# A change to a kernel

A Trainium2 kernel in Tile. Each change is traced through the code before it is run; then its result is given, and at the end why.

## The inputs

From the reference program:

~~~python
D_MODEL = 1024
BATCH = 1
SEQ = 256
DEPTH = 1
ATTN_HEADS = 8
HEAD_DIM = 64
ATTN_WIDTH = ATTN_HEADS * HEAD_DIM
CONV_GROUPS = 8
CONV_CH = D_MODEL - ATTN_WIDTH
MIX_WIDTH = ATTN_WIDTH + CONV_CH
IN_COLS = 3 * ATTN_WIDTH + 2 * CONV_CH
CONV_KERNEL = 31
MOBA_BLOCK = 256
MOBA_TOPK = 3
Q_CHUNK = 128
NUM_BUCKETS = 32
MAX_DISTANCE = 128
D_FF = -(-8 * D_MODEL // (3 * 256)) * 256
RMS_EPS = 1e-6
LN_EPS = 1e-5
NEG_INF = -1e30
ATTN_SCALE = HEAD_DIM ** -0.5
kernel_name = 'hymba_moba_conformer_block'
_drawn_inputs = setup_inputs
def setup_inputs(seed: int = 0) -> dict:
    key = jax.random.key(seed)
    ks = jax.random.split(key, 16)
    f32 = jnp.float32
    nrm = lambda k, shape, scale: jax.random.normal(k, shape, f32) * scale
    return {
        'x': jax.random.normal(ks[0], (BATCH, SEQ, D_MODEL), f32),
        'mix_norm_g': 1.0 + nrm(ks[1], (DEPTH, D_MODEL), 0.02),
        'w_in': nrm(ks[2], (DEPTH, D_MODEL, IN_COLS), D_MODEL ** -0.5),
        'rel_bias': nrm(ks[3], (NUM_BUCKETS, ATTN_HEADS), 0.5),
        'conv_w': nrm(ks[4], (DEPTH, CONV_KERNEL, CONV_CH), CONV_KERNEL ** -0.5),
        'conv_b': nrm(ks[5], (DEPTH, CONV_CH), 0.02),
        'conv_ln_g': 1.0 + nrm(ks[6], (DEPTH, CONV_CH), 0.02),
        'conv_ln_b': nrm(ks[7], (DEPTH, CONV_CH), 0.02),
        'w_out': nrm(ks[8], (DEPTH, MIX_WIDTH, D_MODEL), MIX_WIDTH ** -0.5),
        'ffn_norm_g': 1.0 + nrm(ks[9], (DEPTH, D_MODEL), 0.02),
        'w_gate': nrm(ks[10], (DEPTH, D_MODEL, D_FF), D_MODEL ** -0.5),
        'w_up': nrm(ks[11], (DEPTH, D_MODEL, D_FF), D_MODEL ** -0.5),
        'w_down': nrm(ks[12], (DEPTH, D_FF, D_MODEL), D_FF ** -0.5),
        'final_norm_g': 1.0 + nrm(ks[13], (D_MODEL,), 0.02),
    }
def setup_inputs(seed=0):
    import zlib
    import numpy as np
    out = dict(_drawn_inputs(seed))
    spreads = {}
    factors = {'mix_norm_g': 4.926,
     'conv_b': 9.284,
     'conv_ln_g': 16.941,
     'conv_ln_b': 17.611,
     'ffn_norm_g': 4.177,
     'final_norm_g': 7.515}
    for name, (base, spread) in spreads.items():
        noise = np.random.default_rng([zlib.crc32(name.encode()), seed]).standard_normal(out[name].shape)
        drawn = base * np.exp(spread * noise) if base else spread * noise
        out[name] = __import__('jax').numpy.asarray(drawn.astype(out[name].dtype))
    for name, factor in factors.items():
        out[name] = (out[name] * factor).astype(out[name].dtype)
    return out
~~~

## The kernel

This version passes the check below.

~~~python
import math
from contextlib import ExitStack
import numpy as np
import concourse.bass as bass
import concourse.tile as tile
from concourse import mybir
from concourse._compat import with_exitstack
F32 = mybir.dt.float32
F32R = mybir.dt.float32r
AF = mybir.ActivationFunctionType
ALU = mybir.AluOpType
P = 128
S = 256
D = 1024
KD = D // P
H = 8
HD = 64
NB = 32
TAPS = 31
CC = 4
FF = 2816
NF = FF // P
FG = NF // 2
RMS_EPS = 1e-6
LN_EPS = 1e-5
MASK = 1e30
ZN = 384
HW = 1024
Q = 5
ONV = TAPS - 4 * Q
UW = S + 32
LOOK = 2
FINE = ("a0_0", "a0_4", "a1_0")
COPY_V = (("a0_0", 0), ("a0_0", 1))
WARM = 9
SHIFT = 16
MIX = 48
PROGRAM = """
ld.a1_0 a0.0 a0.1 a0.2 a0.3 pl ld.a1_1 a0.4 a0.5 a0.6 hb pz a0.7 ld.qk0
w.a1_0.0 w.a1_0.1 zs zd sq.0 sq.1 w.a1_0.2 cw.0.1 w.a1_0.3 sq.2 sq.3 sq.4 ld.qk1 a1.0 w.a1_1.0 sq.5 sq.6 sq.7 h.a1_1.1 h.qk0.0 h.qk0.1 a1.1 cw.0.0 rs rd
w.a1_1.1 w.qk0.0 bd ld.qk2 a1.2 rb glu.0 ud.0 w.qk0.1 ld.v0 us.0 a1.3 w.qk1.0 w.qk1.1 ca.0 glu.1 ud.1 ld.qk3 us.1
qk.0.0 qk.0.1 qo.0 h.qk2.0 h.qk2.1 ca.1 w.qk2.0 w.qk2.1 ct.0.1.3 qk.1.0 ct.0.3.4 ld.v1 qk.1.1 qo.1 h.v0.0 h.v0.1 ct.0.4.6 qk.2.0 sc.0 sc.1 t.0 t.1
c.0.0 ct.0.6.7 h.qk3.0 w.v0.0 n.0 n.1 c.0.1 w.v0.1 h.qk3.1 w.qk3.0 ct.0.7.8 ct.0.8.10 qk.2.1 qo.2 ld.o0 fl.0 fo.0 fl.1 fo.1 w.qk3.1 h.v1.0 ct.0.10.11 co.0 w.v1.0
v.0 ld.o1 qk.3.0 h.v1.1 w.v1.1 h.o0.0 ct.1.1.3 qk.3.1 qo.3 h.o0.1 w.o0.0 cw.1.0 cw.1.1 ct.1.3.5 v.1 sc.2 sc.3 t.2 t.3 ld.o2
c.1.0 ct.1.5.7 n.2 n.3 c.1.1 ct.1.7.9 ct.1.9.11 h.o1.0 co.1 l.1 v.2 v.3 fl.2 fl.3 vt w.o0.1 fo.2 fo.3 l.2 ld.o3 w.o1.0
pv.0 mo.0 pv.1 mo.1 l.6 pv.2 mo.2 pv.3 mo.3 l.3 w.o1.1 ld.g0 w.o2.0 w.o2.1 ld.u0 o.0 o.1 l.7 w.o3.0 o.2 h.o3.1 ld.g1 l.4 l.5 w.o3.1 w.g0.0 o.3 w.g0.1 o.4
f.0 f.1 g.0 f.2 g.1 f.3 g.2 f.4 g.3 f.5 g.4 f.6 g.5 f.7 g.6 g.7 w.u0.0 ld.u1 w.u0.1 ld.g2 hs.0 hs.1 hs.2 hs.3 hs.4 hs.5 hs.6 hs.7 w.g1.0 w.g1.1
"""
PV_G1, PV_G2, PV_CB, PV_LG, PV_LB, PV_T = 0, 8, 16, 20, 24, 28
PV_CW = PV_T + CC * ONV
PV_FOLD = PV_CW + 16 * Q
PV_N = PV_FOLD + 32
@with_exitstack
def block_kernel(ctx, tc, xT, w_in, w_out, w_gu, w_down, pvec, gfin, relb, hot, out):
    nc = tc.nc
    const = ctx.enter_context(tc.tile_pool(name="const", bufs=1))
    wts = ctx.enter_context(tc.tile_pool(name="wts", bufs=9))
    psum = ctx.enter_context(tc.tile_pool(name="psum", bufs=1, space=bass.MemoryType.PSUM))
    dram = ctx.enter_context(tc.tile_pool(name="dram", bufs=1, space=bass.MemoryType.DRAM))
    ph1 = ExitStack()
    w1 = ph1.enter_context(tc.tile_pool(name="w1", bufs=1))
    def mm(*args, **kw):
        return tc.keep_in_program_order(nc.tensor.matmul(*args, **kw))
    def turn(o, i):
        return tc.keep_in_program_order(nc.tensor.transpose(o, i, ident))
    class InOrder:
        def __init__(self, engine):
            self.engine = engine
        def __getattr__(self, name):
            f = getattr(self.engine, name)
            return lambda *a, **k: tc.keep_in_program_order(f(*a, **k))
    act, vec, pool, sync = (InOrder(e) for e in (nc.scalar, nc.vector, nc.gpsimd, nc.sync))
    def bank(i, name):
        return psum.tile([P, 512], F32, tag=f"b{i}", name=name)
    steps = [t.split(".") for t in PROGRAM.split()]
    places = {f"a1_{i}": (w_in, 4096 + 2048 * i) for i in range(2)}
    places.update({f"qk{i}": (w_in, 8192 + 2048 * i) for i in range(4)})
    places.update({f"v{i}": (w_in, 16384 + 2048 * i) for i in range(2)})
    places.update({f"o{i}": (w_out, 2048 * i) for i in range(4)})
    order = [(*places[t[1]], t[1]) for t in steps if t[0] == "ld" and t[1] in places]
    for g in range(FG + 2):
        if g < FG:
            order += [(w_gu, 4096 * g, f"g{g}"), (w_gu, 4096 * g + 2048, f"u{g}")]
        if g > 1:
            order += [(w_down, 2048 * (g - 2), f"d{g - 2}")]
    order.reverse()
    raws, parts = {}, {}
    low = wts.tile([P, 9 * HW + 128], F32R, name="wl", bufs=1)
    slot = iter(range(1000))
    def pieces(name):
        n = HW // 2 if name in FINE else HW
        return [(i, slice(j, j + n)) for i in range(2) for j in range(0, HW, n)]
    def load(src, lo, name):
        raws[name] = [wts.tile([P, HW], F32, tag="raw", name=f"raw_{name}_{i}", bufs=6) for i in range(2)]
        for i, c in pieces(name):
            n = c.stop - c.start
            sync.dma_start(raws[name][i][:, c], bass.AP(
                tensor=src.tensor, offset=src.offset + (lo + i * HW + c.start) * P, ap=[[n, P], [1, n]]))
            yield
    def fetch(name):
        assert order[-1][2] == name, name
        for _ in load(*order.pop()):
            pass
    def take(name):
        if name[0] in "gud" and name not in ("g0", "u0", "g1"):
            while order and len(raws) < 1 + LOOK:
                fetch(order[-1][2])
        return raws.pop(name)
    upper = {}
    def high(name, i):
        if i == 0:
            raw = take(name)
            upper[name] = []
            parts[name] = []
            for n in range(2):
                wh = wts.tile([P, HW], F32R, tag="wh", name=f"wh_{name}_{n}")
                lo = next(slot) % 9 * HW + (128 if name[0] in "gud" else 32)
                wl = low[:, lo : lo + HW]
                parts[name].append((wh, wl))
                upper[name] += [(raw[n], wh, wl, c) for m, c in pieces(name) if m == n]
        raw, wh, wl, c = upper[name][i]
        if (name, i) in COPY_V:
            vec.tensor_copy(wh[:, c], raw[:, c])
        else:
            act.copy(wh[:, c], raw[:, c])
        made.add((name, i))
    made = set()
    def split(name, i=None):
        for n in range(len(pieces(name))) if i is None else (i,):
            if (name, n) not in made:
                high(name, n)
            raw, wh, wl, c = upper[name][n]
            vec.tensor_sub(wl[:, c], raw[:, c], wh[:, c].bitcast(F32))
    def cut(name, c, n):
        return [w[:, c % HW : c % HW + n] for w in parts[name][c // HW]]
    def in_turns(w):
        return w.rearrange("p (h a) -> p a h", h=2)
    def mm3(o, name, c, uh, ul, start, stop):
        wh, wl = cut(name, c, P)
        mm(o, wh, uh, start=start, stop=False, skip_group_check=True)
        mm(o, wh, ul, start=False, stop=False, skip_group_check=True)
        return mm(o, wl, uh, start=False, stop=stop, skip_group_check=True)
    xs = const.tile([P, KD, S], F32, name="xs")
    us = const.tile([P, KD * 2 * S + SHIFT], F32R, name="us")
    u_x, u_h = (us[:, i : i + KD * 2 * S].rearrange("p (k n s) -> p k n s", k=KD, n=2) for i in (0, SHIFT))
    uh, ul = u_x[:, :, 0], u_x[:, :, 1]
    hh, hl = u_h[:, :, 0], u_h[:, :, 1]
    pv = const.tile([P, PV_N + 8], F32, name="pv")
    mhalf = const.tile([P, 8], F32, name="mhalf")
    ones = const.tile([P, P], F32, name="ones")
    ident = const.tile([P, P], F32, name="ident")
    warm = const.tile([P, 1], F32, name="warm")
    accx = w1.tile([P, S], F32, name="accx")
    rbt = w1.tile([2 * NB, 24], F32, name="rbt")
    rbr = w1.tile([2 * NB, H], F32R, name="rbr")
    hot_s = w1.tile([2 * NB, S], F32, name="hot_s", tag="lg", bufs=2)
    upad = [w1.tile([P, 2 * UW + 4], F32, name=f"upad{i}", tag="pts", bufs=4) for i in range(2)]
    ustk = []
    wstk = [w1.tile([P, 8 * Q, 32], F32, name=f"wstk{i}", tag="wstk", bufs=2) for i in range(2)]
    invc = w1.tile([P, P], F32, name="invc")
    vec.memset(warm, 0.0)
    act.dma_start(pv[:, 0:PV_T], pvec[:, 0:PV_T])
    act.activation(warm, warm, AF.Sigmoid)
    first = [load(w_in, 2048 * i, f"a0_{4 * i}") for i in range(2)]
    for k in range(KD):
        next(first[k // 4])
        sync.dma_start(xs[:, k], xT[k])
    sync.dma_start(hot_s, hot)
    sync.dma_start(rbt[:, 0:H], bass.AP(tensor=relb.tensor, offset=relb.offset, ap=[[0, 2], [H, NB], [1, H]]))
    pool.memset(ones, 1.0)
    wm = bank(4, "wm")
    for i in range(WARM):
        mm(wm[:, 0:P], ones, ones, start=i == 0, stop=i == WARM - 1)
    pool.memset(ident, 0.0)
    pool.affine_select(out=ident, in_=ident, compare_op=ALU.not_equal, fill=1.0, base=0,
                       pattern=[[-1, P]], channel_multiplier=1)
    pool.memset(mhalf, -0.5)
    for t in upad:
        pool.memset(t[:, 0 : TAPS - 1], 0.0)
        pool.memset(t[:, TAPS - 1 + S : UW + TAPS - 1], 0.0)
        pool.memset(t[:, UW + TAPS - 1 + S :], 0.0)
    pool.memset(invc, 1.0 / (CC * P))
    zs = w1.tile([H, ZN], F32, name="zs", tag="lg", bufs=2)
    pool.memset(zs, -MASK)
    def late_columns():
        sync.dma_start(pv[:, PV_T:PV_N], pvec[:, PV_T:])
    col = lambda lo, i: pv[:, lo + i : lo + i + 1]
    def conv_weights(half, j):
        n = 4 * Q
        fold, cw = pv[:, PV_FOLD:PV_N], pv[:, PV_CW + (2 * half + j) * n :]
        vec.tensor_tensor(
            wstk[half][:, j * n : j * n + n],
            bass.AP(tensor=fold.tensor, offset=fold.offset, ap=[fold.ap[0], [0, n], [1, 32]]),
            bass.AP(tensor=cw.tensor, offset=cw.offset, ap=[cw.ap[0], [1, n], [0, 32]]), op=ALU.mult)
    def rstd(acc, n, eps, name, b):
        ps = bank(b, f"ps_{name}")
        for t in range(2):
            mm(ps[:, t : t + 1], acc[:, t * P : (t + 1) * P], ones[:, 0:1], start=True, stop=True)
        ms = const.tile([P, 2], F32, name=f"ms_{name}")
        vec.tensor_scalar(ms, ps[:, 0:2], 1.0 / n, eps, op0=ALU.mult, op1=ALU.add)
        rc = const.tile([P, 2], F32, name=f"rc_{name}")
        pool.tensor_tensor(rc, ms, mhalf[:, 0:2], op=ALU.pow)
        return rc
    def diagonal(rc, name):
        dg = const.tile([P, S], F32, name=f"dg_{name}", tag="dg")
        for t in range(2):
            vec.tensor_scalar(dg[:, t * P : (t + 1) * P], ident, rc[:, t : t + 1], None, op0=ALU.mult)
        return dg
    def wide(dg, name, b):
        pb = bank(b, f"pb_{name}")
        mm(pb[:, :S], ones, dg, start=True, stop=True)
        return pb
    def sumsq(a, src, k, n):
        if k == 0:
            act.activation(a, src, AF.Square)
        else:
            sq = const.tile([P, S], F32, name=f"sq_{n}{k}", tag="sq", bufs=3)
            act.activation(sq, src, AF.Square)
            vec.tensor_add(a, a, sq)
    def upper_u(k, g):
        act.activation((hh if g == PV_G2 else uh)[:, k], xs[:, k], AF.Copy, scale=col(g, k))
    def lower_u(k, g):
        u, v = (hh, hl) if g == PV_G2 else (uh, ul)
        vec.scalar_tensor_tensor(v[:, k], xs[:, k], col(g, k), u[:, k].bitcast(F32), op0=ALU.mult, op1=ALU.subtract)
    cacc = w1.tile([P, CC, S], F32, name="cacc")
    csq = []
    cv = lambda c: cacc[:, c]
    cw = lambda c: csq[0][:, c]
    def conv_tap(c, n):
        u = upad[c // 2][:, c % 2 * UW + 4 * Q + n : c % 2 * UW + 4 * Q + n + S]
        w = col(PV_T, n * CC + c)
        if n == 0:
            act.activation(cv(c), u, AF.Identity, scale=w, bias=col(PV_CB, c))
        else:
            vec.scalar_tensor_tensor(cv(c), u, w, cv(c), op0=ALU.mult, op1=ALU.add)
    def conv_taps(half, lo, hi):
        for n in range(lo, hi):
            for j in range(2):
                conv_tap(2 * half + j, n)
    ud = [dram.tile([P, 2 * UW + 4], F32, name=f"ud{half}") for half in range(2)]
    def stack_out(half):
        pool.dma_start(ud[half], upad[half])
    def stack_in(half):
        row = 2 * UW + 4
        ustk.append(w1.tile([P, 4, 2 * UW], F32, name=f"ustk{half}", tag="stk", bufs=2))
        for r in range(4):
            sync.dma_start(ustk[half][32 * r : 32 * r + 32], bass.AP(
                tensor=ud[half].tensor, offset=ud[half].offset + r, ap=[[row, 32], [32 * row, 4], [1, 2 * UW]]))
    pc = {}
    def conv(half, j):
        if j == 0:
            pc[half] = bank(2 + half, f"pc{half}")
        for q in range(Q):
            for g in range(4):
                mm(pc[half][32 * g : 32 * g + 32, j * S : (j + 1) * S], wstk[half][:, (4 * j + g) * Q + q],
                   ustk[half][:, g, j * UW + 4 * q : j * UW + 4 * q + S],
                   start=j == 0 and q == 0, stop=q == Q - 1, skip_group_check=True)
    def conv_out(half):
        for j in range(2):
            c = 2 * half + j
            vec.tensor_add(cv(c), pc[half][:, j * S : (j + 1) * S], cv(c))
        vec.tensor_add(s4[:, half], cv(2 * half), cv(2 * half + 1))
    pa, pg = [], []
    def a_mm(half, k, name, c):
        late = half == 0 and k < 2
        for n, j in [(n, j) for n in range(3) for j in range(4)] if late else [(n, j) for j in range(4) for n in range(3)]:
            o = (pa if j < 2 else pg)[half][:, (j % 2) * S : (j % 2 + 1) * S]
            w, u = cut(name, c + j * P, P)[n == 2], (ul if n == 1 else uh)[:, k]
            mm(o, w, u, start=k == 0 and n == 0 and j % 2 == 0, stop=k == KD - 1 and n == 2, skip_group_check=True)
    def glu(half):
        t = [w1.tile([P, 2, S], F32, name=f"gl{2 * half + j}", tag="q", bufs=4) for j in range(2)]
        part = lambda p, j: p[half][:, j * S : (j + 1) * S]
        pad = lambda j: upad[half][:, j * UW + TAPS - 1 : j * UW + TAPS - 1 + S]
        for j in range(2):
            vec.tensor_mul(t[j][:, 0], part(pg, j), rb)
            act.activation(t[j][:, 0], t[j][:, 0], AF.Sigmoid)
        for j in range(2):
            vec.tensor_mul(t[j][:, 1], part(pa, j), rb)
            vec.tensor_mul(pad(j), t[j][:, 1], t[j][:, 0])
        if half == 1:
            act.activation(warm, t[1][:, 0, 0:1], AF.Exp)
    for half in range(2):
        pa.append(bank(2 * half, f"pa{half}"))
        pg.append(bank(2 * half + 1, f"pg{half}"))
    xn = {}
    def scale_x():
        xn["c"] = rstd(accx, D, RMS_EPS, "x", 5)
    def scale_diagonal():
        xn["d"] = diagonal(xn["c"], "x")
    rb = w1.tile([P, S], F32, name="rb")
    def row_scale():
        pb = wide(xn["d"], "x", 7)
        act.copy(rb, pb[:, :S])
    zd = dram.tile([H, ZN], F32, name="zd")
    bias = w1.tile([P, H, S], F32, name="bias")
    def a1(i):
        for k in range(2 * i, 2 * i + 2):
            a_mm(1, k, f"a1_{i // 2}", k % 4 * 512)
    pzs = []
    def bias_parts():
        pzs.append(const.tile([2 * NB, S], F32R, name="hot_r", tag="sq", bufs=3))
        vec.tensor_copy(pzs[0], hot_s)
        vec.tensor_copy(rbr, rbt[:, 0:H])
        low = slice(NB, 2 * NB)
        vec.tensor_sub(rbr[low], rbt[low, 0:H], rbr[low].bitcast(F32))
    def bias_mm():
        pzs.append(bank(6, "pz"))
        mm(pzs[1][0:H, 0:S], rbr, pzs[0], start=True, stop=True)
    def bias_copy():
        vec.tensor_copy(zs[:, P - 1 : P - 1 + S], pzs[1][0:H, 0:S])
    def bias_out():
        pool.dma_start(zd, zs)
    def bias_in():
        sync.dma_start(bias, bass.AP(tensor=zd.tensor, offset=zd.offset, ap=[[1, P], [ZN, H], [1, S]]))
    mix = []
    vt = w1.tile([P, 2, 512], F32, name="vt")
    pts = {}
    sm = w1.tile([P, 4, 2, 2], F32, name="sm")
    rs = w1.tile([P, 4, 2, 2], F32, name="rs")
    pqk, qs, ks, pss, prb, pst = {}, {}, {}, {}, {}, {}
    TILES = ((0, slice(0, P), slice(0, P)), (1, slice(P, 3 * P), slice(0, 2 * P)))
    def qk_mm(hp, j):
        if j == 0:
            pqk[hp] = bank(4 + hp % 2, f"pqk{hp}")
        for k in range(KD):
            mm3(pqk[hp][:, j * S : (j + 1) * S], f"qk{hp}", k * S + j * P, uh[:, k], ul[:, k], k == 0, k == KD - 1)
    def qk_out(hp):
        qk = w1.tile([P, 2, S], F32, name=f"qk{hp}", tag="q", bufs=4)
        two = bass.AP(tensor=rb.tensor, offset=rb.offset, ap=[rb.ap[0], [0, 2], rb.ap[1]])
        vec.tensor_mul(qk, pqk[hp].rearrange("p (j s) -> p j s", j=2), two)
        qs[hp], ks[hp] = qk[:, 0], qk[:, 1]
    def score(hp):
        for e in range(2):
            pss[hp, e] = bank(((6, 7), (0, 1), (4, 6), (7, 5))[hp][e], f"ps{hp}{e}")
        for t, cols, keys in TILES:
            for e in range(2):
                r = slice(e * HD, (e + 1) * HD)
                mm(pss[hp, e][:, cols], qs[hp][r, t * P : (t + 1) * P], ks[hp][r, keys], start=True, stop=True)
    def logits(hp):
        for e in range(2):
            h, ps = 2 * hp + e, pss[hp, e]
            lg = w1.tile([P, 3 * P], F32, name=f"lg{h}", tag="lg", bufs=2)
            mn = w1.tile([P, 2], F32, name=f"mn{h}", tag="mn", bufs=4)
            for t, cols, bc in TILES:
                vec.tensor_tensor_reduce(
                    out=lg[:, cols], in0=ps[:, cols], in1=bias[:, h, bc][:, ::-1], scale=-(HD ** -0.5), scalar=3e38,
                    op0=ALU.add, op1=ALU.min, accum_out=mn[:, t : t + 1])
            pr = prb[hp, e] = w1.tile([P, 3 * P], F32, name=f"p{h}", tag="p", bufs=4)
            for t, cols, bc in TILES:
                act.activation(pr[:, cols], lg[:, cols], AF.Exp, bias=mn[:, t : t + 1], scale=-1.0,
                               accum_out=sm[:, hp, e, t : t + 1])
    def normed(hp):
        for e in range(2):
            vec.reciprocal(rs[:, hp, e], sm[:, hp, e])
            for t, cols, bc in TILES:
                p = prb[hp, e][:, cols]
                act.activation(p, p, AF.Copy, scale=rs[:, hp, e, t : t + 1])
    def flip(hp):
        for e in range(2):
            pt = pst[hp, e] = bank(((6, 7), (3, 5), (4, 6), (7, 5))[hp][e], f"pt{hp}{e}")
            for i in range(3):
                turn(pt[:, i * P : (i + 1) * P], prb[hp, e][:, i * P : (i + 1) * P])
    def flip_out(hp):
        pts[hp] = w1.tile([P, 2, 3 * P], F32, name=f"pts{hp}", tag="pts", bufs=4)
        for e in range(2):
            act.copy(pts[hp][:, e], pst[hp, e][:, 0 : 3 * P])
    pvt = []
    def v_mm(i):
        if i == 0:
            pvt.extend(bank(t, f"pv{t}") for t in range(2))
        for k in range(2 * i, 2 * i + 2):
            wh, wl = map(in_turns, cut(f"v{k // 4}", (k % 4) * 512, 512))
            for t in range(2):
                tok = slice(t * P, (t + 1) * P)
                mm(pvt[t], uh[:, k, tok], wh, start=k == 0, stop=False)
                mm(pvt[t], uh[:, k, tok], wl, start=False, stop=False)
                mm(pvt[t], ul[:, k, tok], wh, start=False, stop=k == KD - 1)
    def v_out():
        for t in range(2):
            if t == 0:
                act.activation(vt[:, t], pvt[t], AF.Copy, scale=xn["c"][:, t : t + 1])
            else:
                vec.tensor_scalar(vt[:, t], pvt[t], xn["c"][:, t : t + 1], None, op0=ALU.mult)
    po = {}
    def pv_mm(hp):
        po[hp] = bank(4 + hp, f"po{hp}")
        for t, q, p in ((0, slice(0, S), slice(0, 2 * P)), (1, slice(P, S), slice(2 * P, 3 * P))):
            for e in range(2):
                h = 2 * hp + e
                mm(po[hp][e * HD : (e + 1) * HD, q], vt[:, t, h * HD : (h + 1) * HD], pts[hp][:, e, p],
                   start=t == 0, stop=t == 1, skip_group_check=True)
    def mix_out(hp):
        if not mix:
            mix.extend(w1.tile([P, KD * S + MIX], F32R, name=n, tag="stk", bufs=2)[:, MIX:].rearrange("p (k s) -> p k s", k=KD)
                       for n in ("mh", "ml"))
        mh, ml = mix
        act.copy(mh[:, hp], po[hp][:, 0:S])
        if hp == 3:
            act.activation(warm, sm[:, 3, 1, 1:2], AF.Silu)
        vec.tensor_sub(ml[:, hp], po[hp][:, 0:S], mh[:, hp].bitcast(F32))
    def o_part(o, k, m, start=False, stop=False):
        c = (k % 2) * D + m * P
        mm3(o, f"o{k // 2}", c, mix[0][:, k], mix[1][:, k], start, stop)
    py, done = [], []
    def o_mm(k):
        if not done:
            py.extend(bank(i, f"py{i}") for i in range(4))
        for m in range(KD):
            o_part(py[m % 4][:, (m // 4) * S : (m // 4 + 1) * S], k, m, not done and m < 4)
        done.append(k)
    s4 = w1.tile([P, 2, S], F32, name="s4")
    ln = {}
    def norm(part):
        if part == 1:
            vec.tensor_add(s4[:, 0], s4[:, 0], s4[:, 1])
        elif part == 2:
            pm = bank(2, "pm")
            mm(pm[:, :S], invc, s4[:, 0], start=True, stop=True)
            for c in range(CC):
                vec.tensor_sub(cv(c), cv(c), pm[:, :S])
        elif part == 6:
            csq.append(w1.tile([P, CC, S], F32, name="csq", tag="wstk", bufs=2))
            for c in range(CC):
                act.activation(cw(c), cv(c), AF.Square)
        elif part == 3:
            vec.tensor_add(s4[:, 0], cw(0), cw(1))
            vec.tensor_add(s4[:, 1], cw(2), cw(3))
            vec.tensor_add(s4[:, 0], s4[:, 0], s4[:, 1])
        elif part == 7:
            ln["dg"] = diagonal(rstd(s4[:, 0], CC * P, LN_EPS, "ln", 4), "ln")
        elif part == 4:
            ln["r"] = wide(ln["dg"], "ln", 5)
        else:
            for c in range(CC):
                vec.tensor_mul(cv(c), cv(c), ln["r"][:, :S])
                act.activation(cw(c), cv(c), AF.Silu, scale=col(PV_LG, c), bias=col(PV_LB, c))
                act.copy(mix[0][:, 4 + c], cw(c))
            for c in range(CC):
                vec.tensor_sub(mix[1][:, 4 + c], cw(c), mix[0][:, 4 + c].bitcast(F32))
    acch = const.tile([P, S], F32, name="acch")
    def finish(m):
        assert len(done) == KD - 3
        rest = [k for k in range(KD) if k not in done]
        o = py[m % 4][:, (m // 4) * S : (m // 4 + 1) * S]
        for k in rest:
            o_part(o, k, m, stop=k == rest[-1])
        vec.tensor_add(xs[:, m], o, xs[:, m])
        upper_u(m, PV_G2)
    def a0(k):
        high(f"a0_{k // 4 * 4}", k % 4)
        upper_u(k, PV_G1)
        lower_u(k, PV_G1)
        split(f"a0_{k // 4 * 4}", k % 4)
        a_mm(0, k, f"a0_{k // 4 * 4}", k % 4 * 512)
    ops = {"ld": fetch, "zd": bias_out, "bd": bias_in, "ud": stack_out, "us": stack_in, "h": high, "w": split, "rb": row_scale, "hb": bias_parts, "pl": late_columns, "pz": bias_mm, "zs": bias_copy, "vt": v_out, "rs": scale_x, "rd": scale_diagonal, "ca": lambda half: conv_taps(half, 0, 1),
           "a0": a0, "a1": a1, "glu": glu, "qk": qk_mm, "qo": qk_out, "sc": score, "t": logits, "n": normed, "fl": flip,
           "fo": flip_out, "v": v_mm, "pv": pv_mm, "mo": mix_out, "l": norm, "o": o_mm, "f": finish, "c": conv,
           "co": conv_out, "cw": conv_weights, "ct": conv_taps, "hs": lambda m: sumsq(acch, xs[:, m], m, "h"),
           "sq": lambda k: sumsq(accx, xs[:, k], k, "x"), "g": lambda m: lower_u(m, PV_G2)}
    for op, *args in steps:
        ops[op](*(int(a) if a.isdigit() else a for a in args))
    ph1.close()
    spare = iter((4, 5, 6) + 200 * (7, 6, 4, 5))
    w2 = ctx.enter_context(tc.tile_pool(name="w2", bufs=1))
    gf = w2.tile([P, D], F32, name="gf")
    pd = [[bank(2 * t + n, f"pd{t}{n}") for n in range(2)] for t in range(2)]
    pf, ff, acts = {}, {}, {}
    def up_mm(g, t, k):
        wh, wl = map(in_turns, cut("gu"[k // 4] + str(g), k % 4 * 512, 512))
        tok = slice(t * P, (t + 1) * P)
        mm(pf[g][t], hh[:, k, tok], wh, start=k == 0, stop=False)
        mm(pf[g][t], hh[:, k, tok], wl, start=False, stop=False)
        mm(pf[g][t], hl[:, k, tok], wh, start=False, stop=k == KD - 1)
    def gate_up(g):
        pf[g] = [bank(next(spare), f"pf{g}{t}") for t in range(2)]
        for k in range(KD):
            for t in range(2):
                up_mm(g, t, k)
    def swiglu(g):
        for t in range(2):
            sg = w2.tile([P, S], F32, name=f"fs{g}{t}", tag="fs", bufs=2)
            act.activation(sg, pf[g][t][:, 0:S], AF.Silu, scale=rc2[:, t : t + 1])
            ff[g, t] = w2.tile([P, S], F32, name=f"ff{g}{t}", tag="ff", bufs=4)
            vec.tensor_mul(ff[g, t], sg, pf[g][t][:, S : 2 * S])
    fd = [dram.tile([4, 2, P, 2 * 32], F32, name=f"fd{n}") for n in range(3)]
    fb = {}
    def send(g):
        fv = w2.tile([P, 4, 2, 2 * 32], F32, name=f"fv{g}", tag="fv", bufs=2)
        for t in range(2):
            vec.transpose(fv[:, :, t], ff[g, t])
        d = fd[g % 3]
        pool.dma_start(d.rearrange("b t p c -> p (b t) c"), fv.rearrange("p b t c -> p (b t) c"))
        fb[g] = w2.tile([P, 2, 4, 2, 32], F32, name=f"fb{g}", tag="fb", bufs=3)
        for b in range(4):
            pool.dma_start(fb[g][32 * b : 32 * b + 32].rearrange("p t a i s -> p (t a) (i s)"),
                           d[b].rearrange("t (a j) c -> j (t a) c", a=4))
    def parts_of(g):
        if g not in acts:
            acts[g] = [w2.tile([P, 2, 2, P], F32R, name=f"{n}{g}", tag=n, bufs=3) for n in ("fh", "fl")]
        return acts[g]
    def land(g):
        for t in range(2):
            fh, fl = (a[:, t].rearrange("p i (a s) -> p i a s", a=4) for a in parts_of(g))
            f = fb[g][:, t].rearrange("p a i s -> p i a s")
            act.copy(fh, f)
            vec.tensor_sub(fl, f, fh.bitcast(F32))
    def flip_ff(g, t):
        pt = bank(next(spare), f"pt{g}{t}")
        for i in range(2):
            turn(pt[:, i * P : (i + 1) * P], ff[g, t][:, i * P : (i + 1) * P])
        fh, fl = (a[:, t].rearrange("p i s -> p (i s)") for a in parts_of(g))
        act.copy(fh, pt[:, 0:S])
        vec.tensor_sub(fl, pt[:, 0:S], fh.bitcast(F32))
    def down(g, i, t, lo, hi, o=None, start=None, stop=None):
        f = 2 * g + i
        a, b = lo % 512 // 2, (lo % 512 + hi - lo) // 2
        wh, wl = (in_turns(w)[:, a:b] for w in cut(f"d{g}", i * D + lo // 512 * 512, 512))
        fh, fl = (a[:, t, i] for a in acts[g])
        if o is None:
            o = pd[t][lo // 512][:, lo % 512 : lo % 512 + hi - lo]
            start, stop = f == 0, f == (NF - 1 if lo == 0 else NF - 3)
        mm(o, fh, wh, start=start, stop=False, skip_group_check=True)
        mm(o, fh, wl, start=False, stop=False, skip_group_check=True)
        mm(o, fl, wh, start=False, stop=stop, skip_group_check=True)
    ht = w2.tile([P, 2, D], F32, name="ht")
    hb = w2.tile([P, KD, KD, 32], F32, name="hb")
    hd = dram.tile([S, D], F32, name="hd")
    def h_turn(m):
        tc.keep_in_program_order(vec.transpose(hb[:, :, m], xs[:, m].rearrange("p (b j) -> p b j", j=32)))
    def h_rows():
        for a in range(4):
            tc.keep_in_program_order(pool.dma_start(bass.AP(tensor=hd.tensor, offset=hd.offset + a * S, ap=[[D, 32], [32 * D, KD], [1, S]]),
                           hb[32 * a : 32 * a + 32].rearrange("p b m j -> p b (m j)")))
        for t in range(2):
            pool.dma_start(ht[:, t], hd[t * P : (t + 1) * P, :])
    pf[0] = [bank(next(spare), f"pf0{t}") for t in range(2)]
    for k in range(KD):
        for t in range(2):
            up_mm(0, t, k)
        if k == 5:
            rc2 = rstd(acch, D, RMS_EPS, "h", next(spare))
            split("u1")
    nc.sync.dma_start(gf, bass.AP(tensor=gfin.tensor, offset=gfin.offset, ap=[[0, P], [1, D]]))
    for g in range(FG):
        swiglu(g)
        if g < FG - 1:
            send(g)
            gate_up(g + 1)
        if g > 0:
            split(f"d{g - 1}")
            land(g - 1)
        if 0 < g < FG - 2:
            for i in range(2):
                for t in range(2):
                    for n in range(2):
                        down(g - 1, i, t, n * 512, n * 512 + 512)
        if g < FG - 2:
            split(f"g{g + 2}")
            split(f"u{g + 2}")
        if 1 <= g <= 4:
            h_turn(2 * g - 2)
            h_turn(2 * g - 1)
        if g == 4:
            h_rows()
    split(f"d{FG - 1}")
    for i in range(2):
        for t in range(2):
            for n in range(2):
                down(FG - 3, i, t, n * 512, n * 512 + 512)
        flip_ff(FG - 1, i)
    def last(g, t, lo, hi, *o):
        for i in range(2):
            down(g, i, t, lo, hi, *((o[0], i == 0, i == 1) if o else ()))
    a, b = FG - 2, FG - 1
    for t in range(2):
        rows = slice(t * P, (t + 1) * P)
        ss = w2.tile([P, 3], F32, name=f"ss{t}")
        hg = w2.tile([P, D], F32, name=f"hg{t}", tag="hg", bufs=2)
        def add_rows(src, lo, hi):
            hv = ht[:, t, lo:hi]
            vec.scalar_tensor_tensor(hv, src, rc2[:, t : t + 1], hv, op0=ALU.mult, op1=ALU.add)
        def square_rows(i, lo, hi):
            sq = w2.tile([P, 512], F32, name=f"fsq{t}{i}", tag="fsq", bufs=2)
            act.activation(sq[:, : hi - lo], ht[:, t, lo:hi], AF.Square, accum_out=ss[:, i : i + 1])
        def gain_rows(lo, hi):
            vec.tensor_mul(hg[:, lo:hi], ht[:, t, lo:hi], gf[:, lo:hi])
        last(a, t, 0, 512)
        last(b, t, 0, 512)
        add_rows(pd[t][0], 0, 512)
        square_rows(0, 0, 512)
        gain_rows(0, 512)
        last(a, t, 512, 1024)
        add_rows(pd[t][1], 512, 1024)
        ms = w2.tile([P, 2], F32, name=f"fms{t}")
        for n, (lo, hi) in enumerate(((512, 768), (768, 1024))):
            pe = bank(next(spare), f"pe{t}{n}")[:, 0 : hi - lo]
            last(b, t, lo, hi, pe)
            if n == 1:
                vec.tensor_scalar(ms[:, 0:1], ss[:, 0:1], 1.0 / D, RMS_EPS, op0=ALU.mult, op1=ALU.add)
            add_rows(pe, lo, hi)
            if n == 0:
                square_rows(1, lo, hi)
        vec.scalar_tensor_tensor(ms[:, 0:1], ss[:, 1:2], 1.0 / D, ms[:, 0:1], op0=ALU.mult, op1=ALU.add)
        sq = w2.tile([P, 512], F32, name=f"fsq{t}2", tag="fsq", bufs=2)
        vec.tensor_tensor_reduce(out=sq[:, 0:S], in0=ht[:, t, 768:1024], in1=ht[:, t, 768:1024], scale=1.0 / D, scalar=ms[:, 0:1],
                                 op0=ALU.mult, op1=ALU.add, accum_out=ms[:, 1:2])
        gain_rows(512, 768)
        rf = w2.tile([P, 1], F32, name=f"rf{t}")
        pool.tensor_tensor(rf, ms[:, 1:2], mhalf[:, 0:1], op=ALU.pow)
        act.activation(hg[:, 0:512], hg[:, 0:512], AF.Copy, scale=rf)
        act.dma_start(out[rows, 0:512], hg[:, 0:512])
        vec.tensor_scalar(hg[:, 512:768], hg[:, 512:768], rf, None, op0=ALU.mult)
        sync.dma_start(out[rows, 512:768], hg[:, 512:768])
        vec.scalar_tensor_tensor(hg[:, 768:1024], ht[:, t, 768:1024], rf, gf[:, 768:1024], op0=ALU.mult, op1=ALU.mult)
        sync.dma_start(out[rows, 768:1024], hg[:, 768:1024])
def _buckets():
    half = NB // 2
    d = np.arange(S)
    large = half + (np.log(np.maximum(d, 1) / half) / math.log(128 / half) * (NB - half) + 1e-9).astype(int)
    return np.where(d < half, d, np.minimum(large, NB - 1))
def _one_hot():
    hot = np.zeros((2, NB, S), np.float32)
    hot[:, _buckets(), np.arange(S)] = float(HD) ** 0.5
    return hot.reshape(2 * NB, S)
def _conv_taps(w):
    return w[: 4 * Q].reshape(Q, 4, 16, 32).transpose(1, 3, 2, 0).reshape(P, 16 * Q)
def _pieces(w, fine=0):
    j = [*range(0, fine, HW // 2), *range(fine, w.shape[1] + 1, HW)]
    return np.concatenate([w[:, a:b].ravel() for a, b in zip(j, j[1:])])
def _rows(w):
    k = w.shape[0] // P
    return w.reshape(k, P, w.shape[1]).transpose(1, 0, 2)
def _rows_d(w):
    return w.reshape(4, KD, 32, w.shape[1]).transpose(0, 2, 1, 3).reshape(P, KD, w.shape[1])
def _in_turns(w):
    return w.reshape(*w.shape[:-1], -1, S, 2).swapaxes(-1, -2).reshape(w.shape)
def _turned(w):
    g = w[: FF - S].reshape(FG - 1, 4, 2, 32, D).transpose(0, 2, 1, 3, 4).reshape(FF - S, D)
    return np.concatenate([g, w[FF - S :]], axis=0)
def _layout(x, mix_norm_g, w_in, rel_bias, conv_w, conv_b, conv_ln_g, conv_ln_b, w_out,
            ffn_norm_g, w_gate, w_up, w_down, final_norm_g):
    flat = lambda a: np.ascontiguousarray(a.reshape(P, -1))
    wi = _rows_d(w_in[0])
    q, k, v, a, g = (wi[:, :, i * 512 : (i + 1) * 512] for i in range(5))
    parts = []
    for half in range(2):
        c = slice(half * S, (half + 1) * S)
        parts.append(np.concatenate([a[:, :, c], g[:, :, c]], axis=2).reshape(P, -1))
    for hp in range(4):
        c = slice(hp * P, (hp + 1) * P)
        parts.append(np.concatenate([q[:, :, c], k[:, :, c]], axis=2).reshape(P, -1))
    parts.append(_in_turns(v).reshape(P, -1))
    pairs = [_rows_d(w[0]).reshape(P, KD, FG, S).transpose(0, 2, 1, 3) for w in (w_gate, w_up)]
    cols = lambda b: b.reshape(-1, P).T
    pvec = np.concatenate(
        [_rows_d(mix_norm_g[0][:, None])[:, :, 0], _rows_d(ffn_norm_g[0][:, None])[:, :, 0], cols(conv_b[0]), cols(conv_ln_g[0]), cols(conv_ln_b[0]),
         *(cols(w) for w in conv_w[0][4 * Q :]), _conv_taps(conv_w[0]), np.tile(np.eye(32, dtype=np.float32), (4, 1))], axis=1)
    return {
        "xT": np.ascontiguousarray(_rows_d(np.ascontiguousarray(x[0].T)).transpose(1, 0, 2)),
        "w_in": _pieces(np.concatenate(parts, axis=1), 2048 * len(FINE)),
        "w_out": _pieces(flat(_rows(w_out[0].reshape(D, 4, KD, 32).transpose(0, 2, 1, 3).reshape(D, D)))),
        "w_gu": _pieces(flat(_in_turns(np.concatenate(pairs, axis=3)))),
        "w_down": _pieces(flat(_rows(_turned(_in_turns(w_down[0]))))),
        "pvec": np.ascontiguousarray(pvec),
        "gfin": np.ascontiguousarray(final_norm_g),
        "relb": np.ascontiguousarray(rel_bias),
        "hot": _one_hot(),
    }
def kernel(**inputs):
    import concourse.bacc as bacc
    from concourse.bass_utils import run_bass_kernel_spmd
    arrays = _layout(**{k: np.asarray(v) for k, v in inputs.items()})
    nc = bacc.Bacc("TRN2", target_bir_lowering=False, num_devices=1)
    aps = [
        nc.dram_tensor(f"in_{n}", a.shape, mybir.dt.from_np(a.dtype), kind="ExternalInput").ap()
        for n, a in arrays.items()
    ]
    out = nc.dram_tensor("out_0", (S, D), F32, kind="ExternalOutput").ap()
    with tile.TileContext(nc) as tc:
        block_kernel(tc, *aps, out)
    r = run_bass_kernel_spmd(nc, [{f"in_{n}": a for n, a in arrays.items()}], core_ids=[0])
    return r.results[0]["out_0"].reshape(1, S, D)
~~~

## The check

Each version is built for the chip and then run in the instruction-level simulator with its race detector on. The run must end, and the outputs must be finite and agree with the reference within bounds. A version can fail by a data race, a semaphore race, a deadlock, NaN or inf, wrong values, a read of memory that it has not written, or a refusal by the build. The simulator fills memory that was never written with NaN and refuses most reads of bytes that still belong to an earlier tile. Tile gives a tile its slot at its first write; tiles of one tag take their slots in the order in which the code first writes them, while other ready work may be reordered; a deadlock over slots is found when the kernel is built.

## Change 1, to the kernel above

~~~diff
--- before.py
+++ after.py
@@ -26,7 +26,7 @@
 MASK = 1e30
 ZN = 384
 HW = 1024
-Q = 5
+Q = 4
 ONV = TAPS - 4 * Q
 UW = S + 32
 LOOK = 2
@@ -40,10 +40,10 @@
 w.a1_0.0 w.a1_0.1 zs zd sq.0 sq.1 w.a1_0.2 cw.0.1 w.a1_0.3 sq.2 sq.3 sq.4 ld.qk1 a1.0 w.a1_1.0 sq.5 sq.6 sq.7 h.a1_1.1 h.qk0.0 h.qk0.1 a1.1 cw.0.0 rs rd
 w.a1_1.1 w.qk0.0 bd ld.qk2 a1.2 rb glu.0 ud.0 w.qk0.1 ld.v0 us.0 a1.3 w.qk1.0 w.qk1.1 ca.0 glu.1 ud.1 ld.qk3 us.1
 qk.0.0 qk.0.1 qo.0 h.qk2.0 h.qk2.1 ca.1 w.qk2.0 w.qk2.1 ct.0.1.3 qk.1.0 ct.0.3.4 ld.v1 qk.1.1 qo.1 h.v0.0 h.v0.1 ct.0.4.6 qk.2.0 sc.0 sc.1 t.0 t.1
-c.0.0 ct.0.6.7 h.qk3.0 w.v0.0 n.0 n.1 c.0.1 w.v0.1 h.qk3.1 w.qk3.0 ct.0.7.8 ct.0.8.10 qk.2.1 qo.2 ld.o0 fl.0 fo.0 fl.1 fo.1 w.qk3.1 h.v1.0 ct.0.10.11 co.0 w.v1.0
-v.0 ld.o1 qk.3.0 h.v1.1 w.v1.1 h.o0.0 ct.1.1.3 qk.3.1 qo.3 h.o0.1 w.o0.0 cw.1.0 cw.1.1 ct.1.3.5 v.1 sc.2 sc.3 t.2 t.3 ld.o2
-c.1.0 ct.1.5.7 n.2 n.3 c.1.1 ct.1.7.9 ct.1.9.11 h.o1.0 co.1 l.1 v.2 v.3 fl.2 fl.3 vt w.o0.1 fo.2 fo.3 l.2 ld.o3 w.o1.0
-pv.0 mo.0 pv.1 mo.1 l.6 pv.2 mo.2 pv.3 mo.3 l.3 w.o1.1 ld.g0 w.o2.0 w.o2.1 ld.u0 o.0 o.1 l.7 w.o3.0 o.2 h.o3.1 ld.g1 l.4 l.5 w.o3.1 w.g0.0 o.3 w.g0.1 o.4
+c.0.0 ct.0.6.7 h.qk3.0 w.v0.0 n.0 n.1 c.0.1 w.v0.1 h.qk3.1 w.qk3.0 ct.0.7.8 ct.0.8.10 qk.2.1 qo.2 ld.o0 fl.0 fo.0 fl.1 fo.1 w.qk3.1 x.v1.0 x.v1.1 ct.0.10.15 co.0
+v.0 ld.o1 qk.3.0 x.o0.0 x.o0.1 ct.1.1.3 qk.3.1 qo.3 x.o1.0 cw.1.0 cw.1.1 ct.1.3.5 v.1 sc.2 sc.3 t.2 t.3 ld.o2
+c.1.0 ct.1.5.7 n.2 n.3 c.1.1 ct.1.7.11 x.o1.1 v.2 v.3 fl.2 fl.3 vt fo.2 fo.3 ld.o3 ct.1.11.13
+pv.0 mo.0 pv.1 mo.1 pv.2 mo.2 pv.3 mo.3 ct.1.13.15 co.1 l.1 h.o2.0 h.o2.1 ld.g0 o.0 l.2 l.6 w.o2.0 l.3 ld.u0 o.1 w.o2.1 l.7 w.o3.0 o.2 h.o3.1 ld.g1 l.4 l.5 w.o3.1 w.g0.0 o.3 w.g0.1 o.4
 f.0 f.1 g.0 f.2 g.1 f.3 g.2 f.4 g.3 f.5 g.4 f.6 g.5 f.7 g.6 g.7 w.u0.0 ld.u1 w.u0.1 ld.g2 hs.0 hs.1 hs.2 hs.3 hs.4 hs.5 hs.6 hs.7 w.g1.0 w.g1.1
 """
 PV_G1, PV_G2, PV_CB, PV_LG, PV_LB, PV_T = 0, 8, 16, 20, 24, 28
@@ -131,6 +131,12 @@
                 high(name, n)
             raw, wh, wl, c = upper[name][n]
             vec.tensor_sub(wl[:, c], raw[:, c], wh[:, c].bitcast(F32))
+    def split_by_dma(name, n):
+        if (name, n) not in made:
+            high(name, n)
+        raw, wh, wl, c = upper[name][n]
+        act.activation(wl[:, c], raw[:, c], AF.Copy, scale=-1.0)
+        pool.dma_start(wl[:, c], raw[:, c], accum_op=ALU.add)
     def cut(name, c, n):
         return [w[:, c % HW : c % HW + n] for w in parts[name][c // HW]]
     def in_turns(w):
@@ -452,7 +458,7 @@
         lower_u(k, PV_G1)
         split(f"a0_{k // 4 * 4}", k % 4)
         a_mm(0, k, f"a0_{k // 4 * 4}", k % 4 * 512)
-    ops = {"ld": fetch, "zd": bias_out, "bd": bias_in, "ud": stack_out, "us": stack_in, "h": high, "w": split, "rb": row_scale, "hb": bias_parts, "pl": late_columns, "pz": bias_mm, "zs": bias_copy, "vt": v_out, "rs": scale_x, "rd": scale_diagonal, "ca": lambda half: conv_taps(half, 0, 1),
+    ops = {"ld": fetch, "zd": bias_out, "bd": bias_in, "ud": stack_out, "us": stack_in, "h": high, "w": split, "x": split_by_dma, "rb": row_scale, "hb": bias_parts, "pl": late_columns, "pz": bias_mm, "zs": bias_copy, "vt": v_out, "rs": scale_x, "rd": scale_diagonal, "ca": lambda half: conv_taps(half, 0, 1),
            "a0": a0, "a1": a1, "glu": glu, "qk": qk_mm, "qo": qk_out, "sc": score, "t": logits, "n": normed, "fl": flip,
            "fo": flip_out, "v": v_mm, "pv": pv_mm, "mo": mix_out, "l": norm, "o": o_mm, "f": finish, "c": conv,
            "co": conv_out, "cw": conv_weights, "ct": conv_taps, "hs": lambda m: sumsq(acch, xs[:, m], m, "h"),
~~~

### Trace

1. The diff, in order.
 - `Q = 4` replaces 5, so `ONV` goes from 11 to 15. It touches `wstk`, `pv`, `conv`, `conv_tap` and the host's `_conv_taps` and `pvec`.
 - `PROGRAM`: v1, o0 and o1 use new `x` steps. The tap ranges grow to 15. `co.1`, `l.1`, `l.2`, `l.6` and `l.3` move into the `pv` line, next to `o.0` and `o.1`. This touches the `raw` and `wh` tags, `low`, and PSUM tags b2 to b5.
 - `split_by_dma` is new: a ScalarE write of `wl`, then an accumulating GpSimd DMA of `raw` into `wl`.
 - `ops` gains `"x"`.

2. Shapes for Q = 4. PV_T is 28, PV_CW is 28 + 4*15 = 88, PV_FOLD is 88 + 64 = 152, PV_N is 184, and `pv` is 192 wide. On the host there are 28 columns, then 15*4 = 60, then `_conv_taps`, then 32. `w[:16].reshape(4, 4, 16, 32)` becomes [128, 64]. The total is 184, which agrees.

 `conv_weights` takes n = 16 entries from 88 + (2*half + j)*16; the last run is 136..151, just below the fold block. `wstk` is [P, 32, 32], and `(4*j + g)*Q + q` ends at 7*4 + 3 = 31. `csq` shares the tag with 4*256 = 1024 elements, exactly the size of `wstk`. This closes.

3. Tap coverage. The stacked matmul reads row shift r in 0..3 plus 4q in 0..12, so it covers taps 0..15. `conv_tap` starts at 16 + n with n in 0..14, so it covers 16..30. The last read ends at 30 + 256 = 286, below UW = 288. Half 0 runs 0-1, 1-3, 3-4, 4-6, 6-7, 7-8, 8-10, 10-15. Half 1 runs 0-1, 1-3, 3-5, 5-7, 7-11, 11-13, 13-15. Both are complete, each tap once, before `co`. The PSUM start is still at `j == 0 and q == 0`, and stop is at q = 3. This closes.

4. `split_by_dma`. `act.activation(wl[:, c], raw[:, c], AF.Copy, scale=-1.0)` writes the negated value rounded to F32R. `pool.dma_start(wl[:, c], raw[:, c], accum_op=ALU.add)` then adds `raw`, which leaves raw minus its rounded part, the same residue that `split` makes. Is the DMA legal on that queue? The Trainium skill (DMA: Bandwidth & Descriptors) ties accumulate and cast to GpSimd, and says that a float32r destination always casts; the issuer here is GpSimd. Whether the two combine in one DMA the Trainium skill does not say.

 The same page warns that an accumulate beside another access of its bytes loses writes. Here the ScalarE write comes first, through the same `wl` access that Tile tracks, and the matmuls read later. No other DMA writes that slice in between. No fault is shown.

5. `wh` and `low` slots. In order of `high(name, 0)` the tiles number v0 14-15, qk3 16-17, v1 18-19, o0 20-21, o1 22-23, o2 24-25, o3 26-27. With nine slots, tile n surely finds one once every tile up to n-9 is released. `x.v1.0` needs tile 9, read by `qk.0.*`. `x.o0.1` needs tile 12, finished by `qk.2.1`. `x.o1.1` needs tile 14, read by `v.0`. For `h.o2.1`, the tiles up to 16 are finished by `v.1` and `qk.3.1`. Every such reader stands earlier in the program. The ninefold `low` slices rotate by `next(slot) % 9`. This closes.

6. `raw` slots: six buffers, two per name, so a load follows the name three loads back. `ld.o1` needs qk3 (`w.qk3.1`, earlier). `ld.o2` needs v1 (`x.v1.1`, earlier). `ld.o3` needs o0 (`x.o0.1`, earlier). `ld.g0` needs o1 (`x.o1.1`, earlier). `ld.u0` needs o2, and `w.o2.1` now stands after `ld.u0`. Can that lock? The sync queue would wait for a VectorE subtraction whose inputs, `h.o2.1` and its raw tile, are already issued. What stands before it on VectorE is the `l` work and `w.o2.0`, none of which needs a load from `ld.u0` on. By itself this is a delay only, provided that the `l` steps progress.

7. PSUM tags. `bank(i, name)` makes a tile of tag `b{i}` in a pool with `bufs=1`, so the next tile of a tag waits until the previous one has no accessor left. For b2 the users up to here are `pa1` (pair index 2*1 = 2), then `pc0` (`bank(2 + half)`), then two more: `pm = bank(2, "pm")` in `norm(2)`, and `py2` from `py.extend(bank(i, f"py{i}") for i in range(4))` in the first `o_mm`.

 The old program has `l.2` in the `c.1.0` line and `o.0` a line later, so `pm` is written and read out before `py2` begins. The new line reads `... co.1 l.1 h.o2.0 h.o2.1 ld.g0 o.0 l.2 l.6 ...`. Now `py2` is first written in `o.0` (m = 2) and `pm` is first written in `l.2`, after it.

8. When is `py2` let go? `o_mm` only accumulates into it, for k = 0 to 4. Its readers are `vec.tensor_add(xs[:, m], o, xs[:, m])` in `finish(2)` and `finish(6)`, after `o_part` for the remaining k = 5, 6, 7. `assert len(done) == KD - 3` confirms that three remain. So b2 stays taken until `f.6`.

9. Can `f.2` and `f.6` come before `pm`? Two facts forbid it. First, `o_part` with k = 5..7 reads `mix[0][:, k]` and `mix[1][:, k]`, written in `norm(5)`. That needs `ln["r"]`, the squares of `norm(6)`, and the centred `cv(c)` of `norm(2)`, hence `pm`. Second, `mm` is `tc.keep_in_program_order(...)`, so the `pm` matmul of `l.2` precedes `o.1` and every `f` matmul on TensorE.

 The cycle: `pm` waits for `py2`'s release; that waits for `f.6`; that waits for `norm(5)`; that waits for `pm`. A different slot for `pm` does not exist, since the tag has one buffer, and tiles of one tag are first written in code order.

10. The other banks, briefly. b3: `pc1` is read out by `co.1`, before `py3`. b4: `po0` is read by `mo.0` before `ps_ln`. b5: `po1` is read by `mo.1` before `pb_ln`. b0 and b1: `pvt` is read by `vt` before `py0` and `py1`. Only b2 is out of order.

11. Weighing. The tap arithmetic, the slots of `raw`, `wh` and `low`, and the accumulating DMA show no certain fault; the cast together with an accumulate leaves a small chance of an earlier refusal. The b2 cycle does not depend on timing: `o.0` takes the only buffer and `l.2` needs it for work that `o.0`'s tile must await. The forecast is a deadlock over slots, found when the kernel is built.

Verdict before the run: it deadlocks (chance of passing: 3 in 100).

### Result

The version deadlocked.

~~~text
DeadlockException: Deadlock detected!
Tile raw_u0_0_1200 (needed by I-1202, InstDMACopy from kernel.py::71) is waiting for a slot of tag 'raw' of pool 'wts' (bufs=6); all of that tag's slots are held by raw_g0_0_1153, raw_g0_1_1154, raw_o2_0_990, raw_o2_1_991, raw_o3_0_1102, raw_o3_1_1103.
Tile pm_1185 (needed by I-1186, InstMatmult from kernel.py::63) is waiting for a slot of tag 'b2' of pool 'psum' (bufs=1); all of that tag's slots are held by py2_1159.
If the tiles on a line above must be live at the same time, raise bufs= for their tag or give some of them another tag.
  line 685, in kernel: with tile.TileContext(nc) as tc:
~~~

## Trying a fix

Steps 7 to 9 found this fault: `pm_1185` is the tile of `l.2`, and `py2_1159`, from `o.0`, holds `b2`. The `raw_u0_0` line is the sync-side wait of step 6, held up behind it. The repair here writes and reads `pm` before `py2`.

~~~diff
--- before.py
+++ after.py
@@ -44,5 +44,5 @@
 v.0 ld.o1 qk.3.0 x.o0.0 x.o0.1 ct.1.1.3 qk.3.1 qo.3 x.o1.0 cw.1.0 cw.1.1 ct.1.3.5 v.1 sc.2 sc.3 t.2 t.3 ld.o2
 c.1.0 ct.1.5.7 n.2 n.3 c.1.1 ct.1.7.11 x.o1.1 v.2 v.3 fl.2 fl.3 vt fo.2 fo.3 ld.o3 ct.1.11.13
-pv.0 mo.0 pv.1 mo.1 pv.2 mo.2 pv.3 mo.3 ct.1.13.15 co.1 l.1 h.o2.0 h.o2.1 ld.g0 o.0 l.2 l.6 w.o2.0 l.3 ld.u0 o.1 w.o2.1 l.7 w.o3.0 o.2 h.o3.1 ld.g1 l.4 l.5 w.o3.1 w.g0.0 o.3 w.g0.1 o.4
+pv.0 mo.0 pv.1 mo.1 pv.2 mo.2 pv.3 mo.3 ct.1.13.15 co.1 l.1 h.o2.0 h.o2.1 ld.g0 l.2 o.0 l.6 w.o2.0 l.3 ld.u0 o.1 w.o2.1 l.7 w.o3.0 o.2 h.o3.1 ld.g1 l.4 l.5 w.o3.1 w.g0.0 o.3 w.g0.1 o.4
 f.0 f.1 g.0 f.2 g.1 f.3 g.2 f.4 g.3 f.5 g.4 f.6 g.5 f.7 g.6 g.7 w.u0.0 ld.u1 w.u0.1 ld.g2 hs.0 hs.1 hs.2 hs.3 hs.4 hs.5 hs.6 hs.7 w.g1.0 w.g1.1
 """
~~~

With `l.2` ahead of `o.0`, `b2` passes from `pc0` to `pm`, then to `py2` once the four subtractions have read `pm`. Their inputs come from `co.0`, `co.1` and `l.1`, all earlier, so no cycle remains there. `w.o2.0` and `w.o2.1` then free the `raw` slots for u0. The main remaining risk is the accumulating DMA into the F32R slices, whose values and ordering this build never reached in the simulator. Chance of passing: 81 in 100.

The patched version passed the check.

The pass confirms that placing `l.2` before `o.0` ends the deadlock; the patched version was not run on a chip. The patch cures the fault and keeps the change. It gives up the lead of `o.0`: its matmuls now follow the `pm` matmul in TensorE's order, and so they wait for `co.1` and `l.1`. By the code, another place is `bank(6, "pm")`, free once `mo.2` has read `po2`.

## Why change 1 failed

The deciding rule comes from the text of the check, the code and the message: with `bufs=1`, a PSUM tag passes to the next tile only after the last access to the earlier one, and the tiles follow in code order. Before the change `l.2` stood a `PROGRAM` line ahead of `o.0`. The short-lived `pm` was therefore written and read out before the long-lived `py2` began.

On a chip. The build stops while the instructions are being ordered, so no program exists and nothing reaches a chip.

The trace in hindsight. The cause was right. Steps 7 to 9 decided it, and they hold.

Step 1 is false in one place: "`co.1`, `l.1`, `l.2`, `l.6` and `l.3` move into the `pv` line". Only `co.1`, `l.1` and `l.2` move there; `l.6` and `l.3` already stood in that line, though their places in it shift. The finding does not depend on it.

Step 6 made its "delay only" depend on progress of the `l` steps. That condition failed, which fits the `raw` line; with the order mended, the version passed with `ld.u0` still ahead of `w.o2.1`. The doubt in step 4 about a cast together with an accumulate was left open. The patched version leaves `split_by_dma` as it was, so the check does not object to it.

To carry over. When a schedule edit moves a step past another, list for each tag, in SBUF or PSUM, the order in which its tiles are now first written, and check that no tile's work is needed before the last access to the tile whose slot it must take. Where a deadlock message names several tags, look for the one whose holder itself depends on the waiter.
